# A change to a kernel

A Trainium2 kernel in Tile. Each change is traced through the code before it is run; then its result is given, and at the end why.

## The inputs

From the reference program:

~~~python
D_MODEL = 1024
BATCH = 1
SEQ = 256
DEPTH = 2
GRID_W = 64
CTX_LEN = 256
N_MIXERS = 2
N_MOD = 6
NORM_EPS = 1e-6
POS_BASE = 10000.0
RNN_WIDTH = 1280
RNN_HEADS = 5
RNN_BLOCK = RNN_WIDTH // RNN_HEADS
CONV_WIDTH = 4
CONV_PAD_LEFT = 2
CONV_PAD_RIGHT = CONV_WIDTH - 1 - CONV_PAD_LEFT
LRU_C = 8.0
LAMBDA_MIN = 0.9
LAMBDA_MAX = 0.999
SGU_WIDTH = 2048
SGU_HEADS = 8
SGU_GROUP = SGU_WIDTH // SGU_HEADS
CHUNK = 128
N_EXPERTS = 64
TOP_K = 8
N_GROUPS = 8
TOPK_GROUPS = 4
EXPERTS_PER_GROUP = N_EXPERTS // N_GROUPS
EXPERT_FF = 256
SHARED_FF = 256
ROUTED_SCALE = 2.5
MOE_BLOCK = 128
kernel_name = 'hybrid_rglru_sgu_moe_dit'
_first_inputs = setup_inputs
_narrow_inputs = setup_inputs
~~~

The reference program's inputs, by name, type and shape:

~~~text
x: float32 [1, 256, 1024]
c: float32 [1, 1024]
ctx: float32 [1, 256, 1024]
c_ctx: float32 [1024]
ada_w: float32 [2, 1024, 6144]
ada_b: float32 [2, 6144]
mix_norm_g: float32 [2, 1024]
ffn_norm_g: float32 [2, 1024]
a_w_in: float32 [1, 1024, 2560]
a_conv_w: float32 [1, 4, 1280]
a_conv_b: float32 [1, 1280]
a_gate_r_w: float32 [1, 2, 5, 256, 256]
a_gate_r_b: float32 [1, 2, 1280]
a_gate_i_w: float32 [1, 2, 5, 256, 256]
a_gate_i_b: float32 [1, 2, 1280]
a_lambda: float32 [1, 2, 1280]
a_w_out: float32 [1, 1280, 1024]
b_w_in: float32 [1, 1024, 4096]
b_ln_g: float32 [1, 2048]
b_ln_b: float32 [1, 2048]
b_w_s: float32 [1, 8, 128, 128]
b_b_s: float32 [1, 8, 128]
b_w_out: float32 [1, 2048, 1024]
router_w: float32 [2, 1024, 64]
router_b: float32 [2, 64]
moe_w_gu: float32 [2, 64, 1024, 512]
moe_w_down: float32 [2, 64, 256, 1024]
shared_w_gu: float32 [2, 1024, 512]
shared_w_down: float32 [2, 256, 1024]
final_norm_g: float32 [1024]
~~~

## The kernel

This version passes the check below. Parts that the changes do not touch are left out, as marked.

~~~python
from collections import deque
from contextlib import ExitStack
import numpy as np
import concourse.bass as bass
import concourse.tile as tile
from concourse import mybir
from concourse.bass import ds
F32 = mybir.dt.float32
F32R = mybir.dt.float32r
BF = mybir.dt.bfloat16
I32 = mybir.dt.int32
AF = mybir.ActivationFunctionType
OP = mybir.AluOpType
AX = mybir.AxisListType
P = 128
D = 1024
KD = 8
T = 256
# ... lines 19 to 28 left out
LATE_FILL = sum(map(sum, FILL)) - 24
# ... lines 30 to 41 left out
    for kind in BATCHES:
# ... lines 43 to 49 left out
    assert not any(v for u, v in by.items() if u)
# ... lines 51 to 79 left out
        out.append([(p, q) for n in (new[0], top, new[1]) for p in range(2) for q in n]
                   + [(2, q) for n in (new[0], top, new[1]) for q in n])
    return out
BATCH_TILES = batch_tiles()
COLS = {}
def make_consts():
# ... lines 86 to 89 left out
        parts.append(np.ascontiguousarray(a, dtype=np.float32))
    i = np.arange(P)
    put("ident", np.eye(P))
    put("ltri", (i[:, None] < i[None, :]).astype(np.float32))
# ... lines 94 to 109 left out
CONSTS = make_consts()
def make_pe():
# ... lines 112 to 119 left out
    both = [e.reshape(-1, 4, P).transpose(2, 1, 0).reshape(P, -1) for e in (er, ec)]
    return np.ascontiguousarray(np.concatenate(both, axis=1).astype(np.float32))
def prep(i):
    g = {k: np.asarray(v) for k, v in i.items()}
    def col(a):
        return a.reshape(-1, P).T
    o = {}
    o["x"] = g["x"].reshape(T, KD, P).transpose(2, 1, 0)
    o["ctx"] = g["ctx"].reshape(T, KD, P).transpose(2, 1, 0)
    o["c"] = col(g["c"])
    o["cc"] = col(g["c_ctx"])
# ... lines 131 to 136 stand in the diff
    o["fin_g"] = col(g["final_norm_g"])
    o["a_in"] = g["a_w_in"].reshape(8, P, 10, 2, P).transpose(2, 1, 3, 0, 4).reshape(10, P, 2048)
    o["a_in"][5] = o["a_in"][5].reshape(P, 2, 2, 512).transpose(0, 2, 1, 3).reshape(P, 2048)
    o["a_cw"] = g["a_conv_w"].reshape(4, 10, P).transpose(2, 0, 1)
    o["a_cb"] = col(g["a_conv_b"])
    o["a_rb"] = g["a_gate_r_b"].reshape(2, 10, P).transpose(2, 0, 1)
    o["a_ib"] = g["a_gate_i_b"].reshape(2, 10, P).transpose(2, 0, 1)
    o["a_lam"] = g["a_lambda"].reshape(2, 10, P).transpose(2, 0, 1)
    for n in "ri":
        o["a_g" + n] = g[f"a_gate_{n}_w"].reshape(2, 5, 2, P, 2, P).transpose(1, 3, 4, 0, 2, 5).reshape(5, P, 2, 512)
    aw = g["a_w_out"].reshape(10, P, 8, P)
    o["a_o1"] = aw[:8].reshape(8, P, 4, 2, P).transpose(2, 1, 3, 0, 4).reshape(4, P, 2048)
    o["a_o2"] = aw[8:].transpose(1, 0, 2, 3).reshape(P, 2048)
    bw = g["b_w_in"].reshape(D, 4096)
    o["b_u"] = bw[:, :2048].reshape(2, 4, P, 4, 512).transpose(3, 0, 2, 1, 4).reshape(8, P, 2048)
    o["b_v"] = bw[:, 2048:].reshape(2, 4, P, 4, 512).transpose(3, 0, 2, 1, 4).reshape(8, P, 2048)
    o["b_out"] = g["b_w_out"].reshape(16, P, 8, P).transpose(2, 1, 0, 3).reshape(8, P, 2048)
    o["b_lg"] = g["b_ln_g"].reshape(1, 2048)
    o["b_lb"] = g["b_ln_b"].reshape(1, 2048)
    o["b_ws"] = g["b_w_s"].reshape(8, P, P).transpose(2, 0, 1)
    o["b_bs"] = g["b_b_s"].reshape(8, P).T
    o["r_w"] = g["router_w"].reshape(2, 8, P, 64).transpose(2, 0, 1, 3)
    o["r_b"] = g["router_b"].reshape(1, 128)
    o["m_gu"] = g["moe_w_gu"].reshape(128, 2, 4, P, 512).transpose(0, 1, 3, 2, 4).reshape(128, 2, P, 2048)
    o["m_dn"] = g["moe_w_down"].reshape(128, 2, P, 2, 512).transpose(0, 2, 3, 1, 4).reshape(128, P, 2048)
    o["s_gu"] = g["shared_w_gu"].reshape(2, 2, 4, P, 512).transpose(0, 1, 3, 2, 4).reshape(2, 2, P, 2048)
    o["s_dn"] = g["shared_w_down"].reshape(2, 2, P, 2, 512).transpose(0, 2, 3, 1, 4).reshape(2, P, 2048)
    o = {k: np.ascontiguousarray(v) for k, v in o.items()}
    o["pe"] = make_pe()
    o["cst"] = CONSTS
    return o
LOAD, LATE = 2.92, 0.5
COST = dict(step=1.3, down2=2.6, ready=1.5, half=3.65, half4=4.6, side=1.0, scatter=3.5, flip=0.25, gather=1.75, down=3.65)
class Stream:
    def __init__(self, nc):
        self.nc = nc
        self.loads, self.tiles, self.where = [], [], []
        self.slots = deque()
        self.freed, self.taken = set(), 0
# ... lines 176 to 183 left out
    def add(self, name, fn, need=None):
# ... lines 185 to 201 left out
    def reserve(self, name):
        n = self.taken
        self.taken += 1
        assert self.loads[n][0] == name, (self.loads[n][0], name)
        return n
    def tile(self, n):
        self.pump()
        assert n < len(self.tiles), (n, self.loads[n][0])
        return self.tiles[n]
    def free(self, n):
        self.freed.add(n)
        self.since[self.where[n]] = self.now
        self.slots.append(self.where[n])
        self.pump()
def build(nc, tc, a, dbg=None):
    es = ExitStack()
    with es:
        pp = es.enter_context(tc.tile_pool(name="pp", bufs=1))
# ... lines 220 to 225 left out
def _body(nc, tc, a, pp, rp, ps, ps1, dr, dbg):
    V, S, G, PE = nc.vector, nc.scalar, nc.gpsimd, nc.tensor
    st = Stream(nc)
    def mm(out, lhsT, rhs, start, stop):
        PE.matmul(out, lhsT, rhs, start=start, stop=stop, skip_group_check=True)
    def mm3(out, wh, wl, xh, xl, start, stop):
        mm(out, wh, xh, start, False)
        mm(out, wh, xl, False, False)
        mm(out, wl, xh, False, stop)
    def bank(shape=(P, 512)):
        return ps.tile(list(shape), F32, name="b")
    def bcast_row(src, n, off=0):
        return bass.AP(tensor=src.tensor, offset=src.offset + off, ap=[[0, P], [1, n]])
# ... lines 239 to 241 left out
    def w(name, ap, need=None, parts=None):
        def fn(t):
            if parts is None:
                nc.sync.dma_start(t[:, :ap.shape[-1]], ap)
            else:
                tv = t.rearrange("p (j g c) -> p j g c", j=2, g=2)
# ... lines 248 to 255 stand in the diff
    for h in range(5):
        for e in [x for p in zip("ACB", FILL[h]) for x in p]:
            if isinstance(e, str):
                plan0.append((e, h))
            else:
                plan0 += [("F", nf + i) for i in range(e)]
# ... lines 262 to 268 stand in the diff
            w("gate", None, parts=[a["a_gr"][i], a["a_gi"][i]])
        elif kind == "C":
            w("a_in", a["a_in"][i])
        elif kind == "O":
            w("a_out", a["a_o1"][i])
        elif kind == "Q":
            w("a_out", a["a_o2"])
        elif kind == "F":
            l, c, k = fillers[i]
            w("ada", a["ada_w"][l, c, k])
    orders = {}
    def moe_loads(l):
        for part, q in [x for b in BATCH_TILES for x in b]:
            def fn(t, q=q, part=part, l=l):
# ... lines 283 to 285 left out
                if part < 2:
                    src = a["m_gu"][ds(e, 1), part]
                else:
                    src = a["m_dn"][ds(e, 1)]
                nc.sync.dma_start(t, src.rearrange("o p f -> (o p) f"))
            st.add(f"m{part}", fn, ("order", l))
    def ffn_loads(l):
        for i in range(2):
            w("s_gu", a["s_gu"][l, i])
        if l == 0:
            for k in range(LATE_FILL, 8):
                w("ada", a["ada_w"][1, 1, k])
        else:
            for k in range(4):
                w("ada", a["ada_h"][1, k])
# ... lines 301 to 317 left out
    cst = pp.tile([P, CONSTS.shape[1]], F32, name="cst")
# ... lines 319 to 321 left out
    xT = pp.tile([P, 8, T], F32, name="xT")
    def small(name, shape, src):
        t = pp.tile([P] + shape, F32, name=name)
        S.dma_start(t, src)
        return t
    C = {k: cst[:, o:o + n] for k, (o, n) in COLS.items()}
    ident = C["ident"]
    adab = pp.tile([P, 2, 6, 8], F32, name="adab")
    mixg = pp.tile([P, 2, 8], F32, name="mixg")
    onesf = pp.tile([P, P], F32, name="onesf")
    V.memset(onesf, 1.0)
# ... lines 333 to 338 left out
    for v in range(2):
        S.activation(out=stat[:, :, v], in_=ccs[:, v, :], func=AF.Silu)
    mod = pp.tile([P, 2, 6, 8], F32, name="mod")
    modc = pp.tile([P, 2, 8], F32, name="modc")
    identb = pp.tile([P, P], BF, name="identb")
    ltrib = pp.tile([P, P], BF, name="ltrib")
    rs_d = pp.tile([P, 2, P], F32, name="rs_d")
    later = {}
    def late_small():
        later["ffng"] = small("ffng", [2, 8], a["ffn_g"])
        later["fing"] = small("fing", [8], a["fin_g"])
        later["s2"] = pp.tile([P, 8], F32, name="s2")
        later["rb"] = pp.tile([P, 2, 64], F32, name="rb")
        S.dma_start(later["rb"].rearrange("p l e -> p (l e)"), bcast_row(a["r_b"], 128))
    def warm(func):
        S.activation(out=warm_t, in_=warm_t, func=func)
    ada_ps = {}
    def ada_mm(n, k, p):
        t = st.tile(n)
        for j in range(4):
            mm(p[32 * j:32 * j + 32, :], stat[:, k, :], t[:, 512 * j:512 * (j + 1)], k == 0, k == 7)
        st.free(n)
    def ada_done(l, c, p, tmp, name, bufs):
        r = tmp.tile([P, 512], F32, name=name, bufs=bufs)
        V.transpose(out=r, in_=p)
# ... lines 364 to 378 stand in the diff
        V.tensor_tensor(out=mod[:, 1, v, :], in0=r.rearrange("p (b r) -> p b r", b=8)[:, :, 0], in1=adab[:, 1, v, :], op=OP.add)
    def ada_step(l, c, k, tmp):
        if k == 0:
            ada_ps[l, c] = bank() if (l, c) == (1, 1) else ps1.tile([P, 512], F32, name="s")
        ada_mm(st.reserve("ada"), k, ada_ps[l, c])
        if k == 7:
            ada_done(l, c, ada_ps[l, c], tmp, "hf", 4)
    def scale_of(out, sc, g):
        V.scalar_tensor_tensor(out=out, in0=sc, scalar=1.0, in1=g, op0=OP.add, op1=OP.mult)
    def rsqrt(m, n):
# ... lines 389 to 391 left out
        V.tensor_scalar(out=q.bitcast(I32), in0=m.bitcast(I32), scalar1=1, scalar2=None, op0=OP.logical_shift_right)
        V.tensor_scalar(out=h, in0=m, scalar1=-0.5, scalar2=None, op0=OP.mult)
        V.tensor_scalar(out=y.bitcast(I32), in0=q.bitcast(I32), scalar1=-1, scalar2=0x5F3759DF, op0=OP.mult, op1=OP.add)
        cols = [slice(i, i + 1) for i in range(n)]
        for _ in range(3):
# ... lines 397 to 401 left out
    def root(m, y):
        q = pp.tile([P, 2], F32, name="rq_r")
        V.reciprocal(out=q, in_=m)
        S.activation(out=y, in_=q, func=AF.Sqrt)
        V.scalar_tensor_tensor(out=m, in0=m, scalar=-0.5, in1=y, op0=OP.mult, op1=OP.mult)
        V.tensor_tensor(out=m, in0=m, in1=y, op=OP.mult)
        V.scalar_tensor_tensor(out=y, in0=m, scalar=1.5, in1=y, op0=OP.add, op1=OP.mult)
    def rstd_of(p, n, out):
        m = pp.tile([P, n], F32, name=f"rs_m{n}")
        V.tensor_scalar(out=m, in0=p, scalar1=1.0 / D, scalar2=EPS, op0=OP.mult, op1=OP.add)
        if n == 4:
            y = rsqrt(m, n)
        else:
            y = pp.tile([P, n], F32, name="rq_y2")
            root(m, y)
        def spread():
            for i in range(n):
                V.tensor_scalar(out=rs_d[:, i % 2, :], in0=ident, scalar1=y[:, i:i + 1], scalar2=None, op0=OP.mult)
                mm(out[:, i * P:(i + 1) * P], onesf, rs_d[:, i % 2, :], i == 0, True)
        return y, spread
    def splitter(tmp, tiles, eng, bufs=4):
        out = []
        def get(q):
            while len(out) < min(q + 3, 4 * len(tiles)):
                i, c = divmod(len(out), 4)
                t = st.tile(tiles[i])[:, 512 * c:512 * c + 512]
                hi = tmp.tile([P, 512], F32R, name="wh", bufs=bufs)
                lo = tmp.tile([P, 512], F32R, name="wl", bufs=bufs)
                S.copy(out=hi, in_=t)
                eng(i, c).tensor_tensor(out=lo, in0=t, in1=hi.bitcast(F32), op=OP.subtract)
                out.append((hi, lo))
                if c == 3:
                    st.free(tiles[i])
            return out[max(q, 0)]
        return get
    def cut(parts, c):
        return [x[:, c * P:c * P + P] for x in parts]
    class Tail:
        def __init__(self, tmp, l, gain, rw, name, bufs, per=2, some=6):
# ... lines 441 to 450 left out
            if rw is not None:
                s2 = later["s2"]
# ... lines 453 to 466 left out
        def square(self, dt):
            n = self.per
            if dt % n == 0:
                self.q = self.tmp.tile([P, n, T], F32, name=self.name, bufs=self.bufs)
            q = self.q[:, dt % n, :]
            S.activation(out=q, in_=xT[:, dt, :], func=AF.Square)
# ... lines 473 to 476 left out
            self.pend.append((dt, q))
        def flush(self):
            if self.router:
                for k, q in self.pend:
                    for tt in range(2):
                        self._mm(self.rt[:, tt, :], xT[:, k, tt * P:(tt + 1) * P], self.rws[:, k, :], k == 7)
            for k, q in self.pend:
                if k < self.some - 1:
                    continue
                if k < self.some:
                    q = self.acc
                for tt in range(2):
                    self._mm(self.ss[:, tt:tt + 1], q[:, tt * P:(tt + 1) * P], onesf[:, 0:1], k == 7)
            self.pend = []
    def mixer0(rx):
      with tc.tile_pool(name="m0", bufs=1) as mp, tc.tile_pool(name="m0t", bufs=2) as tp:
        h0t = [rx.tile([P, 4, 512], F32R, name=f"wx{i}") for i in range(4)]
        def h0(x, k):
            return h0t[2 * x + k // 4][:, k % 4, :]
# ... lines 496 to 501 left out
        rb_ = mp.tile([P, 2, 10], F32, name="rb_")
        ib_ = mp.tile([P, 2, 10], F32, name="ib_")
        lam = mp.tile([P, 2, 10], F32, name="lam")
        pe = tp.tile([P, 272], F32, name="T", bufs=2)
        cx = [tp.tile([P, 4, T], F32, name="I", bufs=2) for _ in range(2)]
        nc.sync.dma_start(pe, a["pe"])
        for k in (0, 4):
# ... lines 509 to 520 stand in the diff
            V.tensor_tensor(out=xv, in0=xv, in1=e, op=OP.add)
        p = bank()
        qx = tp.tile([P, 8, T], F32, name="us", bufs=1)
        qc = [tp.tile([P, 4, T], F32, name="uc", bufs=2) for _ in range(2)]
        for half in range(2):
            for k in (0, 4):
# ... lines 527 to 546 stand in the diff
        s0 = mp.tile([P, 2, 10], F32, name="s0")
        s1 = mp.tile([P, 2, 10], F32, name="s1")
# ... lines 549 to 601 stand in the diff
            us = tp.tile([P, 2, 2, 512], F32R, name="us", bufs=1)
            ucs[h] = uc, us
            def conv(i, p):
                ft = 2 * h + i
                pv = p.rearrange("p (s t) -> p s t", s=2)
                o = uc[:, i]
                S.activation(out=o, in_=pv, func=AF.Identity, scale=cw[:, 2, ft:ft + 1], bias=cb[:, ft:ft + 1])
                for kk, (d0, d1, s0_, s1_) in ((0, (2, T, 0, T - 2)), (1, (1, T, 0, T - 1)), (3, (0, T - 1, 1, T))):
                    V.scalar_tensor_tensor(out=o[:, :, d0:d1], in0=pv[:, :, s0_:s1_], scalar=cw[:, kk, ft:ft + 1],
                                           in1=o[:, :, d0:d1], op0=OP.mult, op1=OP.add)
                of = o.rearrange("p s t -> p (s t)")
                V.tensor_copy(out=us[:, 0, i, :], in_=of)
                V.tensor_tensor(out=us[:, 1, i, :], in0=of, in1=us[:, 0, i, :].bitcast(F32), op=OP.subtract)
# ... lines 615 to 625 stand in the diff
            for jt in range(2):
                ft = 2 * h + jt
                ta, te, ti = (tp.tile([P, 2, 512], F32, name=n, bufs=2) for n in ("T", "Tt", "I"))
                for g in range(2):
                    for d in range(2):
                        p = bank()
                        for k in range(2):
                            mm3(p, *cut(wq(q + 2 * jt + g), 2 * d + k), us[:, 0, k, :], us[:, 1, k, :], k == 0, k == 1)
                        S.activation(out=(ta, ti)[g][:, d, :], in_=p, func=AF.Tanh, scale=0.5, bias=(rb_, ib_)[g][:, d, ft:ft + 1])
                if jt:
                    wq(q + 5)
                for d in range(2):
                    n1, n2 = nz[:, d, ft:ft + 1], nz2[:, d, ft:ft + 1]
                    S.activation(out=te[:, d, :], in_=ta[:, d, :], func=AF.Tanh, scale=n1, bias=n1)
                    S.activation(out=ta[:, d, :], in_=ta[:, d, :], func=AF.Exp, scale=n2, bias=n2)
# ... lines 641 to 645 left out
                held.append((h, jt, y, ta, te, ti))
        def B_end(h, jt, y, ta, te, ti):
            S.activation(out=te, in_=te, func=AF.Sqrt, scale=-0.25)
# ... lines 649 to 651 left out
            for d in range(2):
                r_, s_, i_ = ta[:, d, :], te[:, d, :], ti[:, d, :]
                rv = (lambda z: z[:, ::-1]) if d else (lambda z: z)
                V.tensor_tensor_scan(rv(s_[:, T:]), rv(r_[:, T:]), rv(i_[:, T:]), 0.0, OP.mult, OP.add)
                last = T if d else 2 * T - 1
                dst = s_[:, :T] if d else y[:, jt, :]
                V.tensor_tensor_scan(rv(dst), rv(r_[:, :T]), rv(i_[:, :T]), s_[:, last:last + 1], OP.mult, OP.add)
                if d:
                    V.tensor_tensor(out=y[:, jt, :], in0=y[:, jt, :], in1=dst, op=OP.add)
            if jt:
                if h < 4:
                    done.append(h)
                else:
                    gated(h)
        def Cg(i, q):
            p = bank()
            for j in range(2):
                for k in range(8):
                    mm3(p[:, j * T:(j + 1) * T], *cut(wq(q + 2 * j + k // 4), k % 4), h0(0, k)[:, :T], h0(1, k)[:, :T], k == 0, k == 7)
# ... lines 671 to 677 stand in the diff
        def gated(h):
            yv, gv = ys.pop(h), gs.pop(h)
            hi, lo = (z[:, 2 * h:2 * h + 2, :] for z in (zh, zl))
            V.tensor_tensor(out=yv, in0=yv, in1=gv, op=OP.mult)
            (G if h < 4 else V).tensor_copy(out=hi, in_=yv)
            (G if h < 4 else V).tensor_tensor(out=lo, in0=yv, in1=hi.bitcast(F32), op=OP.subtract)
        def O(i, q):
            ob[i] = bank()
            if i == 0:
                release()
            for j in range(2):
                for f in range(8):
                    mm3(ob[i][:, j * T:(j + 1) * T], *cut(wq(q + 2 * j + f // 4), f % 4), zh[:, f, :], zl[:, f, :],
# ... lines 691 to 693 left out
        def Q(_, q):
            wq(q + 1)
            for i in range(4):
                for j in range(2):
                    for f in range(2):
                        mm3(ob[i][:, j * T:(j + 1) * T], *cut(wq(q + 2 * f + i // 2), 2 * i % 4 + j), zh[:, 8 + f, :], zl[:, 8 + f, :],
                            False, f == 1)
                tail.flush()
                for j in range(2):
                    tail.add(2 * i + j, ob[i][:, j * T:(j + 1) * T])
        tail = None
        for i, (kind, j) in enumerate(plan0):
            if kind == "F":
                l, c, k = fillers[j]
                ada_step(l, c, k, tp)
                wq(4 * sum(u < i for u in users) + 1)
                continue
            if kind == "O" and j == 0:
                tail = Tail(tp, 0, mod[:, 0, 2, :], rw, "hf", 4)
            if kind == "O" and j == 2:
                warm(AF.Sqrt)
# ... lines 715 to 722 stand in the diff
                    S.dma_start(rw, a["r_w"][:, 0])
                if j == 3:
                    V.tensor_scalar(out=later["rb"], in0=later["rb"], scalar1=0.5, scalar2=None, op0=OP.add)
                if j == 4:
                    st.grow(rx, "wx", 4)
        tail.flush()
        return tail
    def mixer1(tail):
      rsb = bank()
      _, spread = rstd_of(tail.ss, 2, rsb)
      warm(AF.Gelu_apprx_tanh)
      ada_p = bank()
      ada = [st.reserve("ada") for _ in range(4)]
      for i in range(MID1):
          ada_half(ada[i], i, ada_p)
      spread()
      for i in range(MID1, 4):
          ada_half(ada[i], i, ada_p)
      with tc.tile_pool(name="m1", bufs=1) as mp, tc.tile_pool(name="m1t", bufs=2) as tp:
        h1 = mp.tile([P, 2, 8, T], F32R, name="h1")
        s_ = mp.tile([P, 8], F32, name="s_")
        v = [mp.tile([P, 2, 512], F32, name="v", bufs=5) for _ in range(4)]
        u = mp.tile([P, 2, 2048], F32, name="u")
        scale_of(s_, mod[:, 1, 1, :], mixg[:, 1, :])
        f = u.rearrange("p a (k t) -> p (a k) t", t=T)
        def low(k):
            V.scalar_tensor_tensor(out=h1[:, 1, k, :], in0=f[:, k, :], scalar=mod[:, 1, 0, k:k + 1],
                                   in1=h1[:, 0, k, :].bitcast(F32), op0=OP.add, op1=OP.subtract)
        base = st.taken
        names = ["b_v"] * 8 + ["b_u"] * 8 + ["b_out"] * 8
        assert [st.reserve(n) for n in names] == list(range(base, base + 24))
        wq = splitter(tp, list(range(base, base + 24)), lambda i, c: G if i in (0, 8) else V)
        for k in range(8):
            V.scalar_tensor_tensor(out=f[:, k, :], in0=xT[:, k, :], scalar=s_[:, k:k + 1], in1=rsb[:, :T], op0=OP.mult, op1=OP.mult)
            S.activation(out=h1[:, 0, k, :], in_=f[:, k, :], func=AF.Identity, bias=mod[:, 1, 0, k:k + 1])
            if k:
                low(k - 1)
            if 0 < k < 5:
                wq(k - 3)
# ... lines 762 to 772 left out
        def proj(c, dst, after, mid=None):
            pb = [bank(), bank()]
            for k in range(8):
                if mid and k == MIDK:
                    mid()
                wts = wq(8 * c + k)
# ... lines 779 to 810 left out
        def spatial(c, tt):
            p = bank()
            for i in range(2):
                g = 2 * c + i
                mm(p[:, 256 * i:256 * i + 256], ws[:, g, :], v[c][:, tt, 256 * i:256 * i + 256], i == 0, True)
# ... lines 816 to 821 left out
        def turn(c, tt, z):
            if c not in zl:
                zl[c] = mp.tile([P, 4, T], F32R, name="v", bufs=5)
            p = bank()
            for j in range(4):
                PE.transpose(p[:, j * P:(j + 1) * P], z[:, j * P:(j + 1) * P], ident)
# ... lines 828 to 832 left out
        for c in range(4):
            for tt in range(2):
                pend.append((c, tt, spatial(c, tt)))
# ... lines 836 to 839 left out
        warm(AF.Sqrt)
        tl = Tail(tp, 1, mod[:, 1, 2, :], rw, "z", 4)
        for dt in range(8):
            p = bank()
            for f in range(16):
                mm3(p[:, :T], *cut(wq(64 + 4 * dt + f // 4), f % 4), zh[:, f, :], zl[f // 4][:, f % 4, :], f == 0, f == 15)
            tl.flush()
            tl.add(dt, p[:, :T])
        tl.flush()
# ... lines 849 to 856 stand in the diff
        hl = mp.tile([P, 8, T], F32R, name="hl")
        def into_x(d, y):
            V.scalar_tensor_tensor(out=xT[:, d, :], in0=y, scalar=mod[:, l, 5, d:d + 1], in1=xT[:, d, :], op0=OP.mult, op1=OP.add)
        ups = deque()
        def up(n):
            for _ in range(n):
                if ups:
                    fn, tile_, cost = ups.popleft()
                    if tile_ is not None:
                        st.now = max(st.now, min(st.arrival(tile_), 1e8))
                    fn()
                    st.now += cost
        def until(tiles):
            while ups:
# ... lines 871 to 873 left out
                n = ups[0][1]
                if t < 1e8 and n is not None and st.arrival(n) >= t:
                    break
                up(1)
            st.now = max(st.now, max(st.arrival(n) for n in tiles))
        def lower(i, c):
            return V if c % 2 else G
# ... lines 881 to 899 stand in the diff
            hi, lo = [], []
            def ready():
                hi.append(tp.tile([P, 2, T], F32R, name="fh", bufs=1))
                lo.append(tp.tile([P, 2, T], F32R, name="fl", bufs=1))
                fv = f[0].rearrange("p (k t) -> p k t", k=2)
                if gate is not None:
                    p = bank()
                    mm(p[:, :T], gate.to_broadcast([P, P]), agt[0], True, True)
# ... lines 908 to 910 left out
                wq(-1)
            def step(c):
                pb2 = [bank(), bank()]
                for k in range(2):
                    wts = wq(2 * c + k)
                    for d in range(4):
                        mm3(pb2[d // 2][:, T * (d % 2):T * (d % 2) + T], *cut(wts, d), hi[0][:, k, :], lo[0][:, k, :], k == 0 and d % 2 == 0, k == 1)
                for d in range(4):
                    into_x(4 * c + d, pb2[d // 2][:, T * (d % 2):T * (d % 2) + T])
            ups.append((ready, n, COST["ready"]))
            ups.extend([(lambda c=c: step(c), n, COST["down2"]) for c in range(2)])
        agt = []
        st.dma = st.now
        st.due = [min(x, st.now) for x in st.due]
        sgu = [st.reserve("s_gu") for _ in range(2)]
        if l == 0:
            ada = {k: st.reserve("ada") for k in range(LATE_FILL, 8)}
            ada_p = ada_ps[1, 1]
            for k in range(LATE_FILL, MIDF):
                ada_mm(ada[k], k, ada_p)
        else:
            ada = [st.reserve("ada") for _ in range(4)]
            ada_p = bank()
            for i in range(2):
                ada_half(ada[i], i, ada_p)
        ngu = [[st.reserve("n_gu") for _ in range(2)] for _ in range(NAT)]
        sdn = st.reserve("s_dn")
        ndn = [st.reserve("n_dn") for _ in range(NAT)]
        prev = (over_all(sgu, lambda i, c: G if i == 0 and c < 2 else lower(i, c)), sdn, None)
        for e in range(NAT):
            f = over_all(ngu[e])
            all_down(*prev)
# ... lines 943 to 948 stand in the diff
        S.activation(out=sc, in_=sc, func=AF.Tanh, scale=0.5)
        spread()
        if l == 0:
            for k in range(MIDF, 8):
                ada_mm(ada[k], k, ada_p)
        else:
            for i in range(2, 4):
                ada_half(ada[i], i, ada_p)
        rsc = tp.tile([P, 512], F32, name="fl", bufs=1)[:, :T]
        S.copy(out=rsc, in_=rsb[:, :T])
        hT = tp.tile([P, 8, T], F32, name="Y", bufs=2)
        def h_part(k):
            G.tensor_tensor(out=hT[:, k, :], in0=xT[:, k, :], in1=rsc, op=OP.mult)
            S.activation(out=hT[:, k, :], in_=hT[:, k, :], func=AF.Identity, scale=s2[:, k:k + 1], bias=mod[:, l, 3, k:k + 1])
            S.copy(out=hh[:, k, :], in_=hT[:, k, :])
        def h_low(k):
            (G if k < 3 else V).tensor_tensor(out=hl[:, k, :], in0=hT[:, k, :], in1=hh[:, k, :].bitcast(F32), op=OP.subtract)
        for k in range(4):
            h_part(k)
            if k:
                h_low(k - 1)
# ... lines 970 to 972 left out
        V.scalar_tensor_tensor(out=sel, in0=sc, scalar=0.5, in1=rb[:, l, :].unsqueeze(1).to_broadcast([P, 2, 64]), op0=OP.mult, op1=OP.add)
        gm = mp.tile([P, 2, 8, 8], F32, name="gm")
        for tt in range(2):
# ... lines 976 to 978 left out
        V.tensor_tensor(out=gs, in0=gm[:, :, :, 0], in1=gm[:, :, :, 1], op=OP.add)
        m8 = mp.tile([P, 2, 8], F32, name="m8")
        for tt in range(2):
# ... lines 982 to 984 left out
        for tt in range(2):
            V.match_replace(out=kp[:, tt, :], in_to_replace=m8[:, tt, :], in_values=gs[:, tt, :], imm_value=-3e38)
        V.tensor_scalar(out=kp, in0=kp, scalar1=-2e38, scalar2=-1e30, op0=OP.is_gt, op1=OP.mult)
        selv = sel.rearrange("p t (g e) -> p (t g) e", g=8)
        V.tensor_tensor(out=selv, in0=selv, in1=kp.rearrange("p t g -> p (t g)").unsqueeze(2).to_broadcast([P, 16, 8]), op=OP.add)
        m8b = mp.tile([P, 2, 8], F32, name="m8b")
        mk = mp.tile([P, 2, 64], F32, name="mk")
        for tt in range(2):
            V.max(out=m8b[:, tt, :], in_=sel[:, tt, :])
            V.match_replace(out=mk[:, tt, :], in_to_replace=m8b[:, tt, :], in_values=sel[:, tt, :], imm_value=-3e38)
        V.tensor_scalar(out=mk, in0=mk, scalar1=-2e38, scalar2=None, op0=OP.is_le)
        mb = mp.tile([P, 2, 2, 64], BF, name="mb")
# ... lines 997 to 1003 stand in the diff
        for tt in range(2):
            mm(ncol, mb[:, tt].rearrange("p c e -> p (c e)"), onesb[:, 0:1], tt == 0, tt == 1)
        for tt in range(2):
            mm(nrow, onesb, mb[:, tt, 0, :], False, tt == 1)
        mm(pos[:, 0, :], ltrib, mb[:, 0, 0, :], False, True)
        mm(pos[:, 1, :], ltrib, mb[:, 1, 0, :], False, False)
        mm(pos[:, 1, :], onesb, mb[:, 0, 0, :], False, True)
# ... lines 1011 to 1014 left out
        V.tensor_scalar(out=kc, in0=ncol, scalar1=64.0, scalar2=C["kcol"], op0=OP.mult, op1=OP.add)
        kr = mp.tile([P, 64], F32, name="kr")
        V.scalar_tensor_tensor(out=kr, in0=nrow, scalar=64.0, in1=C["krow"], op0=OP.mult, op1=OP.add)
        junk = rs_d[:, 0, :]
        rank = mp.tile([P, 1], F32, name="rank")
        V.scalar_tensor_tensor(out=junk[:, :64], in0=kr, scalar=kc, in1=onesf[:, :64], op0=OP.is_gt, op1=OP.mult, accum_out=rank)
        pb = mp.tile([P, 128], F32, name="pb")
        V.scalar_tensor_tensor(out=pb, in0=C["rk"], scalar=rank, in1=C["blk"], op0=OP.is_equal, op1=OP.mult)
        po = bank()
        mm(po[0:1, 0:64], C["ecol"][0:64, :], pb[0:64, 0:64], True, True)
        order = mp.tile([1, 64], I32, name="order")
        V.tensor_scalar(out=order, in0=po[0:1, 0:64], scalar1=float(64 * l), scalar2=None, op0=OP.add)
        orders[l] = order
        st.ready.add(("order", l))
        st.now = st.dma = max(st.now, st.dma)
        st.pump()
        V.tensor_scalar(out=sc, in0=sc, scalar1=0.5, scalar2=0.5, op0=OP.mult, op1=OP.add)
        V.tensor_copy(out=nc_, in_=ncol)
        V.scalar_tensor_tensor(out=ag[:, :, 0:64], in0=pos, scalar=1.0, in1=mk, op0=OP.add, op1=OP.mult)
        for tt in range(2):
            V.scalar_tensor_tensor(out=ag[:, tt, 64:], in0=sc[:, tt, :], scalar=1.0, in1=mk[:, tt, :],
                                   op0=OP.mult, op1=OP.mult, accum_out=gsum[:, tt:tt + 1])
        V.reciprocal(out=gsum, in_=gsum)
        for tt in range(2):
            V.tensor_scalar(out=ag[:, tt, 64:], in0=ag[:, tt, 64:], scalar1=gsum[:, tt:tt + 1], scalar2=2.5, op0=OP.mult, op1=OP.mult)
        dump(f"ag{l}", ag)
        pt = bank()
        for tt in range(2):
            PE.transpose(pt[:, tt * P:(tt + 1) * P], ag[:, tt, :], ident)
        agt.append(mp.tile([P, T], F32, name="agt"))
        V.tensor_copy(out=agt[0], in_=pt[:, :T])
        for k in range(6, 8):
# ... lines 1047 to 1060 stand in the diff
        V.tensor_copy(out=aqt, in_=p1[:, :T])
        for tt in range(2):
# ... lines 1063 to 1069 stand in the diff
        V.tensor_copy(out=flag, in_=pf[0:1, 0:1])
        def overflow():
            fv = nc.values_load(flag[0:1, 0:1], min_val=0, max_val=64)
            with tc.If(fv > 0):
                pg = bank()
                mm(pg[0:64, :T], ident[:, 64:128], agt[0], True, True)
# ... lines 1076 to 1081 left out
                with tc.For_i(0, E, 1) as r:
# ... lines 1083 to 1085 left out
                    pq = [bank() for _ in range(2)]
                    for i in range(2):
                        nc.sync.dma_start(wo, a["m_gu"][ds(r + 64 * l, 1), i].rearrange("o p f -> (o p) f"))
                        for k in range(4):
                            for f in range(4):
                                mm(pq[f // 2][:, T * (f % 2):T * (f % 2) + T], wo[:, 512 * k + f * P:512 * k + f * P + P], hT[:, 4 * i + k, :],
                                   i + k + f % 2 == 0, i == 1 and k == 3)
                    pv = [p.rearrange("p (k t) -> p k t", k=2) for p in pq]
                    S.activation(out=fv, in_=pv[0], func=AF.Silu)
# ... lines 1095 to 1097 left out
                    for dt in range(8):
                        p = bank()
                        for k in range(2):
                            mm(p[:, :T], wo[:, 1024 * (dt // 4) + 512 * k + dt % 4 * P:1024 * (dt // 4) + 512 * k + dt % 4 * P + P], fv[:, k, :], k == 0, k == 1)
# ... lines 1102 to 1104 left out
            s = tp.tile([P, 2, 256], F32R, name="S", bufs=2)
# ... lines 1106 to 1152 left out
        def gate_up(g, ks=range(8)):
# ... lines 1154 to 1159 left out
            for k in ks:
                for q, j, o, wd in rr:
                    mm(p[o:o + wd, :], xg[:, k, b0 + o:b0 + o + wd], st.tile(wt[q][k // 4])[:, 512 * (k % 4):512 * (k % 4) + 512], k == 0, k == 7)
# ... lines 1163 to 1180 left out
        def down(g):
# ... lines 1182 to 1184 left out
            for c in range(2):
                p = bank()
                for k in range(2):
                    for q, j, o, wd in rr:
                        mm(p[o:o + wd, :], o_[:, k, o:o + wd], st.tile(wt[q][2])[:, 1024 * c + 512 * k:1024 * c + 512 * k + 512], k == 0, k == 1)
                hi = y[:, 0, 512 * c:512 * c + 512]
                S.activation(out=hi, in_=p, func=AF.Copy, scale=gts[g])
# ... lines 1192 to 1197 left out
        def scatter(b, tl=None):
            for d2 in range(4):
                p = bank()
                for i in range(2):
                    for n in range(4):
                        g = 2 * b + n // 2
                        mm(p[:, 256 * i:256 * i + 256], ys[g][:, n % 2, (2 * d2 + i) * P:(2 * d2 + i + 1) * P], STs[g], n == 0, n == 3)
# ... lines 1205 to 1211 left out
        def spend(what):
            st.now += COST[what]
        build_s(0)
        for tt in range(2):
            for half in range(2):
                p = bank()
                for k in range(4):
                    PE.transpose(p[:, k * P:(k + 1) * P], hT[:, 4 * half + k, tt * P:(tt + 1) * P], ident)
# ... lines 1220 to 1226 stand in the diff
        spend("gather")
        overflow()
        for b in range(NB):
            g0, g1 = 2 * b, 2 * b + 1
# ... lines 1231 to 1236 left out
            for i, g in enumerate((g0, g1)):
                qs = sorted({u[0] for u in GROUPS[g]})
                for part in range(2):
                    until([wt[q][part] for q in qs])
                    gate_up(g, range(4 * part, 4 * part + 4))
                    spend("half4" if len(qs) == 4 else "half")
# ... lines 1243 to 1258 left out
        up(len(ups))
        tl = Tail(tp, l, None, None, "xg", 1, 8, SOME)
        warm(AF.Sqrt)
# ... lines 1262 to 1277 left out
        for tt in range(2):
# ... lines 1279 to 1285 left out
    with tc.tile_pool(name="rx", bufs=1) as rx:
        tail = mixer0(rx)
        tail = moe(0, tail)
        dump("x1", xT)
        tail = mixer1(tail)
# ... lines 1291 to 1305 left out
~~~

## The check

Each version is built for the chip and then run in the instruction-level simulator with its race detector on. The run must end, and the outputs must be finite and agree with the reference within bounds. A version can fail by a data race, a semaphore race, a deadlock, NaN or inf, wrong values, a read of memory that it has not written, or a refusal by the build. The simulator fills memory that was never written with NaN and refuses most reads of bytes that still belong to an earlier tile. Tile gives a tile its slot at its first write; tiles of one tag take their slots in the order in which the code first writes them, while other ready work may be reordered; a deadlock over slots is found when the kernel is built. The race detector takes semaphore waits and drains, with what follows from them, as order. Queue order serves between TensorE's matmuls and transposes, except in the row-tile case below; on another engine it does not order a compute instruction's write after an earlier compute instruction's read, whatever the distance. It also counts as data races, when nothing orders them, two engines on one PSUM bank and 32-partition quadrant, reads included; two matmuls from different row tiles of one tiling mode into one bank and quadrant; and two Pool instructions in which different Q7 cores both read or both write the same 16 partitions, the cores being counted from each operand's start partition. A wait on an engine's compute instruction covers its earlier compute instructions. Most reads of SBUF or PSUM bytes last written under another tensor's name are refused, padding included.

## Change 1, to the kernel above

~~~diff
--- before.py
+++ after.py
@@ -131,6 +131,8 @@
     o["ada_w"] = g["ada_w"].reshape(2, 8, P, 3, 2, 8, 4, 32).transpose(0, 3, 1, 2, 6, 4, 5, 7).reshape(2, 3, 8, P, 2048)
     o["ada_h"] = (g["ada_w"][1].reshape(4, 2, P, 3, 2, 8, 4, 32)[:, :, :, 2].transpose(3, 0, 2, 1, 5, 4, 6)
                   .reshape(2, 4, P, 2048))
+    o["ada_0"] = (g["ada_w"][0].reshape(4, 2, P, 3, 2, 2, 4, 4, 32)[:, :, :, 0].transpose(4, 0, 2, 1, 6, 3, 5, 7)
+                  .reshape(2, 4, P, 2048))
     o["ada_b"] = g["ada_b"].reshape(2, 6, 8, P).transpose(3, 0, 1, 2)
     o["mix_g"] = g["mix_norm_g"].reshape(2, 8, P).transpose(2, 0, 1)
     o["ffn_g"] = g["ffn_norm_g"].reshape(2, 8, P).transpose(2, 0, 1)
@@ -248,8 +250,11 @@
                 for o, q in enumerate(parts):
                     nc.sync.dma_start(tv[:, :, o, :], q)
         st.add(name, fn, need)
-    for k in range(8):
-        w("ada", a["ada_w"][0, 0, k])
+    for i in range(4):
+        w("ada", a["ada_0"][0, i])
+    w("a_in", a["a_in"][5])
+    for i in range(4):
+        w("ada", a["ada_0"][1, i])
     ada_q = [(0, 1), (0, 2), (1, 0)]
     fillers = [(l, c, k) for l, c in ada_q for k in range(8)] + [(1, 1, k) for k in range(LATE_FILL)]
     plan0, nf = [], 0
@@ -262,7 +267,7 @@
                 nf += e
     assert nf == len(fillers)
     plan0 += [("O", i) for i in range(4)] + [("Q", 0)]
-    for kind, i in plan0:
+    for kind, i in plan0[1:]:
         if kind == "A":
             w("a_in", a["a_in"][5 + i])
         elif kind == "B":
@@ -364,15 +369,19 @@
         r = r.rearrange("p (b r) -> p b r", b=16)
         V.tensor_tensor(out=mod[:, l, 2 * c:2 * c + 2, :], in0=r[:, :, 0].rearrange("p (v k) -> p v k", v=2),
                         in1=adab[:, l, 2 * c:2 * c + 2, :], op=OP.add)
-        if l == 0 and c == 0:
-            V.tensor_tensor(out=modc, in0=r[:, :, 1].rearrange("p (v k) -> p v k", v=2),
-                            in1=adab[:, 0, 0:2, :], op=OP.add)
     def ada_half(n, i, p):
         t = st.tile(n)
         for k in range(2):
             for j in range(4):
                 mm(p[32 * j:32 * j + 32, :256], stat[:, 2 * i + k, :], t[:, 1024 * k + 256 * j:1024 * k + 256 * j + 256], i + k == 0, i + k == 4)
         st.free(n)
+    def ada_first_done(hf, p, tmp):
+        r = tmp.tile([P, 512], F32, name="hf", bufs=4)[:, :256]
+        V.transpose(out=r, in_=p[:, :256])
+        r = r.rearrange("p (v k r) -> p v k r", v=2, k=4)
+        ks = slice(4 * hf, 4 * hf + 4)
+        for x, to in ((0, mod[:, 0, 0:2, ks]), (1, modc[:, :, ks])):
+            V.tensor_tensor(out=to, in0=r[:, :, :, x], in1=adab[:, 0, 0:2, ks], op=OP.add)
     def ada_half_done(v, p, tmp, name, bufs):
         r = tmp.tile([P, 512], F32, name=name, bufs=bufs)[:, :256]
         V.transpose(out=r, in_=p[:, :256])
@@ -509,12 +518,12 @@
             nc.sync.dma_start(xT[:, k:k + 4], a["x"][:, k:k + 4])
         for k in (0, 4):
             nc.sync.dma_start(cx[k // 4], a["ctx"][:, k:k + 4])
-        S.dma_start(cst, a["cst"])
-        S.dma_start(adab, a["ada_b"])
-        S.dma_start(mixg, a["mix_g"])
+        nc.sync.dma_start(cst, a["cst"])
+        nc.sync.dma_start(adab, a["ada_b"])
+        nc.sync.dma_start(mixg, a["mix_g"])
         st.grow(rp, "wr", RING)
         for t_, n_ in ((cw, "a_cw"), (cb, "a_cb"), (rb_, "a_rb"), (ib_, "a_ib"), (lam, "a_lam")):
-            S.dma_start(t_, a[n_])
+            nc.sync.dma_start(t_, a[n_])
         for half, e in ((0, pe[:, :16].rearrange("p (k r) -> p k r", k=4).unsqueeze(3).to_broadcast([P, 4, 4, 64])),
                         (1, pe[:, 16:].rearrange("p (k c) -> p k c", k=4).unsqueeze(2).to_broadcast([P, 4, 4, 64]))):
             xv = xT[:, 4 * half:4 * half + 4, :].rearrange("p k (r c) -> p k r c", r=4)
@@ -527,21 +536,16 @@
                 q = qc[k // 4] if half else qx[:, k:k + 4]
                 S.activation(out=q, in_=cx[k // 4] if half else xT[:, k:k + 4, :], func=AF.Square)
                 for i in range(4):
-                    mm(p[:, half * T:(half + 1) * T], onesf, q[:, i, :], half == 0 and k + i == 0, k + i == 7)
+                    for tt in range(2):
+                        mm(p[:, 2 * half + tt:2 * half + tt + 1], q[:, i, tt * P:(tt + 1) * P], onesf[:, 0:1], half + k + i + tt == 0, k + i == 7)
         rsb = bank()
-        pc = mp.tile([P, 4], F32, name="pc")
-        for i in range(4):
-            V.scalar_tensor_tensor(out=rs_d[:, 0, :], in0=p[:, i * P:(i + 1) * P], scalar=1.0, in1=ident, op0=OP.mult, op1=OP.mult,
-                                   accum_out=pc[:, i:i + 1])
-        _, spread = rstd_of(pc, 4, rsb)
-        for k in range(3):
-            ada_step(0, 0, k, tp)
+        _, spread = rstd_of(p[:, 0:4], 4, rsb)
         spread()
         xn = [tp.tile([P, 4, T], F32, name="Tt", bufs=2) for _ in range(2)]
         xn, cx = ([z[k // 4][:, k % 4, :] for k in range(8)] for z in (xn, cx))
-        for half, src, dst in ((0, [xT[:, k, :] for k in range(8)], xn), (1, cx, cx)):
-            for k in range(8):
-                V.tensor_tensor(out=dst[k], in0=src[k], in1=rsb[:, half * T:(half + 1) * T], op=OP.mult)
+        for ks in (range(4), range(4, 8)):
+            for half, src, dst, k in [(0, xT, xn, k) for k in ks] + [(1, cx, cx, k) for k in ks]:
+                V.tensor_tensor(out=dst[k], in0=src[k] if half else src[:, k, :], in1=rsb[:, half * T:(half + 1) * T], op=OP.mult)
         nz = mp.tile([P, 2, 10], F32, name="nz")
         nz2 = mp.tile([P, 2, 10], F32, name="nz2")
         s0 = mp.tile([P, 2, 10], F32, name="s0")
@@ -549,53 +553,41 @@
         s2 = mp.tile([P, 2, 10], F32, name="s2")
         S.activation(out=s0, in_=lam, func=AF.Abs)
         S.activation(out=s0, in_=s0, func=AF.Exp, scale=-1.0)
-        for k in range(3, 8):
-            ada_step(0, 0, k, tp)
         sx = mp.tile([P, 8], F32, name="sx")
         sc = mp.tile([P, 8], F32, name="sc")
-        scale_of(sx, mod[:, 0, 1, :], mixg[:, 0, :])
-        scale_of(sc, modc[:, 1, :], mixg[:, 0, :])
         def split_eng(i, c):
             kind, j = plan0[users[i]]
             return G if kind in "ACOB" else V
         users = [i for i, e in enumerate(plan0) if e[0] != "F"]
-        base = st.taken
-        wq = splitter(tp, [base + i for i in users], split_eng)
-        for k in range(8):
-            if k in range(1, 5):
-                wq(k - 3)
-            for half, src, s_, b_ in ((0, xn, sx, mod[:, 0, 0, :]), (1, cx, sc, modc[:, 0, :])):
-                S.activation(out=h0(0, k)[:, half * T:(half + 1) * T], in_=src[k], func=AF.Identity,
-                             scale=s_[:, k:k + 1], bias=b_[:, k:k + 1])
+        base = 8
+        wq = splitter(tp, [4] + [base + i for i in users[1:]], split_eng)
+        def first_half(hf):
+            pa = bank()
+            for i in range(4):
+                ada_half(st.reserve("ada"), i, pa)
+            ada_first_done(hf, pa, tp)
+            ks = range(4 * hf, 4 * hf + 4)
+            kv = slice(4 * hf, 4 * hf + 4)
+            scale_of(sx[:, kv], mod[:, 0, 1, kv], mixg[:, 0, kv])
+            scale_of(sc[:, kv], modc[:, 1, kv], mixg[:, 0, kv])
+            for k in ks:
+                if 0 < k < 5:
+                    wq(k - 3)
+                for half, src, s_, b_ in ((0, xn, sx, mod[:, 0, 0, :]), (1, cx, sc, modc[:, 0, :])):
+                    S.activation(out=h0(0, k)[:, half * T:(half + 1) * T], in_=src[k], func=AF.Identity,
+                                 scale=s_[:, k:k + 1], bias=b_[:, k:k + 1])
+            fs = []
+            for k in ks:
+                f = tp.tile([P, 2, T], F32, name="hf", bufs=4)
+                for half, src, s_, b_ in ((0, xn, sx, mod[:, 0, 0, :]), (1, cx, sc, modc[:, 0, :])):
+                    V.tensor_scalar(out=f[:, half], in0=src[k], scalar1=s_[:, k:k + 1], scalar2=b_[:, k:k + 1], op0=OP.mult, op1=OP.add)
+                fs.append((k, f))
+                if len(fs) > 1:
+                    h_low(*fs[-2])
+            h_low(*fs[-1])
         def h_low(k, f):
             V.tensor_tensor(out=h0(1, k), in0=f.rearrange("p s t -> p (s t)"),
                                                    in1=h0(0, k).bitcast(F32), op=OP.subtract)
-        fs = []
-        for k in range(8):
-            f = tp.tile([P, 2, T], F32, name="hf", bufs=4)
-            for half, src, s_, b_ in ((0, xn, sx, mod[:, 0, 0, :]), (1, cx, sc, modc[:, 0, :])):
-                V.tensor_scalar(out=f[:, half], in0=src[k], scalar1=s_[:, k:k + 1], scalar2=b_[:, k:k + 1], op0=OP.mult, op1=OP.add)
-            fs.append(f)
-            if k:
-                h_low(k - 1, fs[k - 1])
-        h_low(7, fs[7])
-        V.tensor_scalar(out=s1, in0=s0, scalar1=2.0, scalar2=None, op0=OP.add)
-        V.reciprocal(out=s1, in_=s1)
-        V.tensor_tensor(out=s0, in0=s0, in1=s1, op=OP.mult)
-        V.tensor_tensor(out=s1, in0=s0, in1=s0, op=OP.mult)
-        nterm = 9
-        V.memset(s2, 1.0 / (2 * nterm + 1))
-        for i in range(nterm - 1, -1, -1):
-            V.tensor_tensor(out=s2, in0=s2, in1=s1, op=OP.mult)
-            V.tensor_scalar(out=s2, in0=s2, scalar1=1.0 / (2 * i + 1), scalar2=None, op0=OP.add)
-        V.tensor_tensor(out=s2, in0=s2, in1=s0, op=OP.mult)
-        V.tensor_scalar(out=s1, in0=lam, scalar1=0.0, scalar2=-2.0, op0=OP.min, op1=OP.mult)
-        V.scalar_tensor_tensor(out=nz, in0=s2, scalar=4.0, in1=s1, op0=OP.mult, op1=OP.add)
-        V.tensor_scalar(out=nz2, in0=nz, scalar1=-2.0, scalar2=None, op0=OP.mult)
-        for t_ in (rb_, ib_):
-            V.tensor_scalar(out=t_, in0=t_, scalar1=0.5, scalar2=None, op0=OP.mult)
-        V.tensor_copy(out=identb, in_=ident)
-        V.tensor_copy(out=ltrib, in_=C["ltri"])
         ucs = {}
         def A(h, q):
             uc = tp.tile([P, 2, 2, T], F32, name="uc", bufs=2)
@@ -615,11 +607,36 @@
             ps_ = [bank(), bank()]
             steps = [(i, k) for g in (0, 4) for k in range(g, g + 4) for i in range(2)] if h == 0 else [(i, k) for i in range(2) for k in range(8)]
             for i, k in steps:
+                if (h, i, k) == (0, 0, 4):
+                    yield
                 mm3(ps_[i], *cut(wq(q + (2 * (k // 4) + i if h == 0 else 2 * i + k // 4)), k % 4), h0(0, k), h0(1, k), k == 0, k == 7)
                 if k == 7:
                     wq(q + 3 + 2 * i)
                     conv(i, ps_[i])
                     release()
+        held, done = deque(), []
+        first_half(0)
+        assert st.reserve("a_in") == 4
+        a0 = A(0, 0)
+        next(a0)
+        first_half(1)
+        V.tensor_scalar(out=s1, in0=s0, scalar1=2.0, scalar2=None, op0=OP.add)
+        V.reciprocal(out=s1, in_=s1)
+        V.tensor_tensor(out=s0, in0=s0, in1=s1, op=OP.mult)
+        V.tensor_tensor(out=s1, in0=s0, in1=s0, op=OP.mult)
+        nterm = 9
+        V.memset(s2, 1.0 / (2 * nterm + 1))
+        for i in range(nterm - 1, -1, -1):
+            V.tensor_tensor(out=s2, in0=s2, in1=s1, op=OP.mult)
+            V.tensor_scalar(out=s2, in0=s2, scalar1=1.0 / (2 * i + 1), scalar2=None, op0=OP.add)
+        V.tensor_tensor(out=s2, in0=s2, in1=s0, op=OP.mult)
+        V.tensor_scalar(out=s1, in0=lam, scalar1=0.0, scalar2=-2.0, op0=OP.min, op1=OP.mult)
+        V.scalar_tensor_tensor(out=nz, in0=s2, scalar=4.0, in1=s1, op0=OP.mult, op1=OP.add)
+        V.tensor_scalar(out=nz2, in0=nz, scalar1=-2.0, scalar2=None, op0=OP.mult)
+        for t_ in (rb_, ib_):
+            V.tensor_scalar(out=t_, in0=t_, scalar1=0.5, scalar2=None, op0=OP.mult)
+        V.tensor_copy(out=identb, in_=ident)
+        V.tensor_copy(out=ltrib, in_=C["ltri"])
         def B(h, q):
             uc, us = ucs.pop(h)
             y = ys[h] = tp.tile([P, 2, T], F32, name="hf", bufs=4)
@@ -671,7 +688,6 @@
             gs[i] = tp.tile([P, 2, T], F32, name="hf", bufs=4)
             S.activation(out=gs[i].rearrange("p f t -> p (f t)"), in_=p, func=AF.Gelu_apprx_tanh)
         ob = {}
-        held, done = deque(), []
         def release():
             if held:
                 B_end(*held.popleft())
@@ -715,8 +731,12 @@
             if kind == "B":
                 while done:
                     gated(done.pop())
+            if i == 0:
+                for _ in a0:
+                    pass
+                continue
             n = st.reserve({"A": "a_in", "C": "a_in", "B": "gate", "O": "a_out", "Q": "a_out"}[kind])
-            {"A": A, "B": B, "C": Cg, "O": O, "Q": Q}[kind](j, 4 * users.index(n - base))
+            deque({"A": A, "B": B, "C": Cg, "O": O, "Q": Q}[kind](j, 4 * users.index(n - base)) or (), 0)
             if kind == "C":
                 if j == 1:
                     late_small()
@@ -849,8 +869,6 @@
         return tl
     def moe(l, tail):
       rsb = bank()
-      rstd, spread = rstd_of(tail.ss, 2, rsb)
-      warm(AF.Silu)
       with tc.tile_pool(name=f"e{l}", bufs=1) as mp, tc.tile_pool(name=f"e{l}t", bufs=2) as tp:
         rb, s2 = later["rb"], later["s2"]
         hh = mp.tile([P, 8, T], F32R, name="hh")
@@ -881,19 +899,18 @@
         def over_all(ns, eng=None):
             wq = splitter(tp, ns, eng or lower, 3)
             f, p = [], []
-            def step(k):
-                if k == 0:
+            def step(k, x):
+                if k + x == 0:
                     p.extend(ps1.tile([P, 512], F32, name="s") for _ in range(2))
                 wts = wq(k)
-                for x in range(2):
-                    for j in range(2):
-                        mm3(p[x][:, T * j:T * j + T], *cut(wts, 2 * x + j), hh[:, k, :], hl[:, k, :], k == 0 and j == 0, k == 7)
-                if k == 7:
+                for j in range(2):
+                    mm3(p[x][:, T * j:T * j + T], *cut(wts, 2 * x + j), hh[:, k, :], hl[:, k, :], k == 0 and j == 0, k == 7)
+                if k + x == 8:
                     f.append(tp.tile([P, 512], F32, name="hf", bufs=2))
                     S.activation(out=f[0], in_=p[0], func=AF.Silu)
                     V.tensor_tensor(out=f[0], in0=f[0], in1=p[1], op=OP.mult)
             ups.append((lambda: wq(-1), ns[0], 0.0))
-            ups.extend([(lambda k=k: step(k), ns[min(k + 2, 7) // 4], COST["step"]) for k in range(8)])
+            ups.extend([(lambda k=k, x=x: step(k, x), ns[min(k + 2, 7) // 4], COST["step"] / 2) for k in range(8) for x in range(2)])
             return f
         def all_down(f, n, gate):
             wq = splitter(tp, [n], lower, 3)
@@ -943,6 +960,8 @@
             prev = (f, ndn[e], ident[:, 64 + e:65 + e])
         all_down(*prev)
         up(1)
+        rstd, spread = rstd_of(tail.ss, 2, rsb)
+        warm(AF.Silu)
         sc = mp.tile([P, 2, 64], F32, name="sc")
         for tt in range(2):
             V.scalar_tensor_tensor(out=sc[:, tt, :], in0=tail.rt[:, tt, :], scalar=rstd[:, tt:tt + 1], in1=tail.csh, op0=OP.mult, op1=OP.add)
@@ -997,7 +1016,6 @@
         V.tensor_copy(out=mb, in_=mk.unsqueeze(2).to_broadcast([P, 2, 2, 64]))
         if l == 0:
             ada_done(1, 1, ada_p, tp, "hf", 2)
-        up(1)
         pc = bank()
         pos = pc[:, 0:128].rearrange("p (t e) -> p t e", t=2)
         nrow, ncol = pc[:, 128:192], pc[:, 192:193]
@@ -1047,14 +1065,14 @@
             h_part(k)
         for k in range(3, 8):
             h_low(k)
-        up(2)
+        up(4)
         if l:
             ada_half_done(5, ada_p, tp, "hf", 2)
         cape = mp.tile([P, 1], F32, name="cape")
         V.scalar_tensor_tensor(out=junk[:, :64], in0=pb[:, :64], scalar=1.0, in1=C["cap"], op0=OP.mult, op1=OP.mult, accum_out=cape)
         over = mp.tile([P, 1], F32, name="over")
         V.tensor_tensor(out=over, in0=nc_, in1=cape, op=OP.is_gt)
-        up(1)
+        up(2)
         p1, p2 = bank(), bank()
         mm(p1[:, :T], pb, agt[0], True, True)
         aqt = mp.tile([P, T], BF, name="aqt")
@@ -1063,7 +1081,7 @@
             mm(p2[:, tt * P:(tt + 1) * P], agt[0][:, tt * P:(tt + 1) * P], pb, tt == 0, True)
         agq = mp.tile([P, 2, 128], F32, name="agq")
         V.tensor_copy(out=agq, in_=p2[:, :T].rearrange("p (t q) -> p t q", t=2))
-        up(1)
+        up(2)
         pf = bank()
         mm(pf[0:1, 0:1], over[0:64, :], onesf[0:64, 0:1], True, True)
         flag = mp.tile([1, 1], I32, name="flag")
@@ -1220,7 +1238,7 @@
                 hi = xt[:, 0, tt, 512 * half:512 * half + 512]
                 S.copy(out=hi, in_=p)
                 V.tensor_tensor(out=xt[:, 1, tt, 512 * half:512 * half + 512], in0=p, in1=hi.bitcast(F32), op=OP.subtract)
-        up(2)
+        up(4)
         gather(0, 0)
         gather(0, 1)
         spend("gather")
~~~

### Trace

1. Hunks in order.
 - `prep`: new `ada_0`, shape (2, 4, P, 2048).
 - Load list: four `ada`, `a_in[5]`, four `ada`; then `plan0[1:]`.
 - `ada_done` loses its `modc` write; `ada_first_done` is new (tag "hf", `mod`, `modc`).
 - Eight constant and parameter DMAs move from the Scalar queue to the Sync queue.
 - Square sums become [P,1] matmuls into columns 0 to 3 of `p`; `pc` goes; normalisation runs by halves.
 - `first_half(hf)` replaces `ada_step(0, 0, k)`; `A` becomes a generator; the lambda arithmetic moves later.
 - The dispatch drains generators with `deque(..., 0)`.
 - `moe`: `rstd_of` and `warm` move; `over_all` steps are halved; one `up(1)` goes and the four later counts double.

2. Layout of `ada_0`. The input reshape has 4·2·128 = 1024 rows and 3·2·2·4·4·32 = 6144 columns. After `[:, :, :, 0]` the axes are (i, k, p, v, hf, kk, j, r). `transpose(4, 0, 2, 1, 6, 3, 5, 7)` gives (hf, i, p, k, j, v, kk, r), and 2·4·2·4·32 = 2048. `ada_half` reads `t[:, 1024 * k + 256 * j:...+256]`, which is exactly (v, kk, r) for one k and j. Its row is 2i+k, matching `stat[:, 2 * i + k, :]`.

3. Transposed result. Row 32j+x, column (v, kk, r) of `pa` becomes partition 32j+r, column (v, kk, x). `rearrange("p (v k r) -> p v k r", v=2, k=4)` followed by index x gives [P,2,4], as do `mod[:, 0, 0:2, ks]`, `modc[:, :, ks]` and `adab[:, 0, 0:2, ks]`. x = 0 and 1 are the two silu columns written by `stat[:, :, v]`. Start fires at i+k = 0, once for each of four column quadrants; stop fires at i+k = 4, which only i=3, k=1 reaches. Columns outside 0..255 are not read.

4. Load numbering. Indices 0–3 and 5–8 are `ada`; 4 is `a_in`. `plan0[0]` is ("A", 0), since zip starts with "A". Entry i ≥ 1 is load 9 + (i−1) = 8 + i, so `base = 8` agrees. `first_half(0)` reserves 0..3, `assert st.reserve("a_in") == 4` holds, `first_half(1)` reserves 5..8, and plan entry 1 then reserves 9. `n - base` gets i back. For i=0 the loop drains `a0` and continues without reserving.

5. Is load 4 present when split early? In `first_half(0)` `wq(-2)`, `wq(-1)`, `wq(0)` call `st.tile(4)` after `ada_half` freed 0..3, so at least those slots can carry it. At `next(a0)`, `wq(1)` makes the fourth chunk and frees 4. No fifth chunk is made then: q=0, k<4 asks only for 0 and 1. `first_half(1)` calls `wq(1)`, a no-op. After resuming, `wq(2)` makes chunk 4 in the slot of chunk 0, whose eight-step reads are all already emitted. By then loads 0..8 are freed, as many as before the first look at the second user in the old order.

6. Generator order. `next(a0)` stops at (0, 0, 4), before `conv` or `release`, so the later definition of `release` is not met. `h_low`, `ucs` and `held` exist before use. Steps for k 0..3 read `h0(0, k)` and `h0(1, k)`, both written for 0..3 by `first_half(0)`, including `h_low(*fs[-1])`. Steps 4..7 follow `first_half(1)`. `A` for h > 0 never yields and `deque(gen, 0)` runs it; functions returning None fall to `()`.

7. Slots there. "hf" with 4 buffers sees r, f0..f3, r, f4..f7: each new write waits only for earlier Vector readers already in program order. `uc` and `us` are named at `next(a0)` but first written in `conv`, after `qx` and `qc` were read by matmuls. "b" banks are first written p, rsb, pa, ps_[0], ps_[1], pa; p, rsb and the first pa have all their readers earlier, so only the two accumulators stay live beside the last pa. Their groups occupy different banks, so the interleaved `start` does not clear their bits; the Trainium skill's PSUM page gives the bank and written quadrants as the cleared region.

8. Square sums. lhsT is `q[:, i, tt*P:...]` [128,128], rhs `onesf[:, 0:1]`, output [128,1]. Only the first matmul has start, so columns 1..3 find clear bits and overwrite, then accumulate 8 terms. Columns 0,1 are x and 2,3 the context, matching `spread`'s `out[:, i * P:(i + 1) * P]`. `rstd_of` reads one PSUM input on Vector, which is legal. All four columns are written.

9. Normalisation: `src[k] if half else src[:, k, :]` indexes the list `cx` or the tensor `xT` correctly; `cx` in place is elementwise. All eight are done before `first_half`.

10. DMA move. The Sync queue gets `cst`, `adab`, `mixg` before the ring loads and the small ones after; ring loads go to fresh slots, so nothing ahead waits on what stands behind. Do readers follow? `ident` is first read in `spread`, `cw` in `conv`, `lam` in the Abs activation, all after their DMAs in the code, and Tile adds the waits.

11. `moe` `rstd_of`. `tail.ss` is now read after the early `ada` matmuls, next to the read of `tail.rt`. Tail's allocation lines are left out. Could a longer-held bank deadlock? Only `up(1)`, which is `wq(-1)`, runs from `ups` in between, with no bank; one `ada` bank may be written. `tail.rt` lives through that span in the kernel above too, and `rsb` is first written in the later `spread`. `rstd` is first used in the `sc` line, after its new place.

12. Halved steps. `k + x == 0` only at (0,0), `k + x == 8` only at (7,1). The second `wq(k)` adds no chunk. With 3 buffers chunk k+2 displaces k−1, whose x=1 reads were emitted earlier in the queue. Start at k=0, j=0 for each x is one per bank. The tile `p[1]` is first written in the next item; no other "s" write stands between in the printed code.

13. Counts of `up`. Afterwards 4+2+2+4 = 12 half-steps run: k = 0..5, where k = 0..6 ran before. `wq(5)` already makes chunk 7 and frees the second `s_gu` tile, so ring state before the gather agrees. The first step now comes after all `h_part` and `h_low`, so `hh` and `hl` are written. The model in `until` is partly left out.

14. Weighing. No changed access was found unordered or misindexed. The riskiest is the early split of load 4 between the two halves, closed by `base = 8` with `[4] + [base + i for i in users[1:]]` and the frees in `ada_half`. What remains unseen is the stream's pump and Tail's banks. The forecast is that the version passes.

Verdict before the run: it passes the check (chance of passing: 86 in 100).

### Result

The version passed the check.

## Why change 1 passed

A near version was refused by the build:

~~~text
AssertionError: tensor_tensor partition size mismatch: AP[0] has 128 partitions, AP[1] has 256 partitions
  line 1322, in kernel: build(nc, tc, aps)
  line 227, in build: _body(nc, tc, a, pp, rp, ps, ps1, dr, dbg)
  line 1306, in _body: tail = mixer0(rx)
  line 549, in mixer0: V.tensor_tensor(out=dst[k], in0=src[k], in1=rsb[:, half * T:(half + 1) * T], op=OP.mult)
~~~

From that version to this one:

~~~diff
--- before.py
+++ after.py
@@ -546,6 +546,5 @@
         for ks in (range(4), range(4, 8)):
             for half, src, dst, k in [(0, xT, xn, k) for k in ks] + [(1, cx, cx, k) for k in ks]:
-                src = src[k] if half else src[:, k, :]
-                V.tensor_tensor(out=dst[k], in0=src[k], in1=rsb[:, half * T:(half + 1) * T], op=OP.mult)
+                V.tensor_tensor(out=dst[k], in0=src[k] if half else src[:, k, :], in1=rsb[:, half * T:(half + 1) * T], op=OP.mult)
         nz = mp.tile([P, 2, 10], F32, name="nz")
         nz2 = mp.tile([P, 2, 10], F32, name="nz2")
~~~

The normalisation loop is the easy place to break. `src` is the whole tensor `xT` when `half` is 0 and the list `cx` when it is 1, so the two need different indexing, once each. The line that keeps it right is `in0=src[k] if half else src[:, k, :]`. It gives [128, 256] either way, as `dst[k]` has and as the slice `rsb[:, half * T:(half + 1) * T]` covers.

The near version first rebound `src = src[k] if half else src[:, k, :]` and then still passed `in0=src[k]`. On the first trip (half 0, k 0) `src` is already `xT[:, 0, :]`, shape [128, 256]. The second index takes away the partition axis and leaves the 256 token columns in front. That is the message's "AP[1] has 256 partitions" beside 128. The rule that both operands need the same partition count comes from the message.

The two versions printed differ only there, so the run pins this line.

The regrouping by halves also holds: both groups of four k are normalised before `first_half(0)` reads `xn` and `cx`. There the `[4]` in `[4] + [base + i for i in users[1:]]` gives the early load its number 4, and `base = 8` numbers the later ones from 9. The pass shows this in the simulator only; a chip run is not run.

The trace in hindsight. The forecast was right. Step 9 decided the place where the near version failed: it checked that `src[k] if half else src[:, k, :]` indexes list and tensor correctly.

Step 5 has one false phrase, "chunk 0, whose eight-step reads are all already emitted". Chunk 0 serves i=0 with k 0 to 3, four steps; the eight steps before the `yield` share chunks 0 and 1. The conclusion stands.

Steps 10, 11 and 13 rested partly on left-out lines: the stream's growth, Tail's banks and the model in `until`. The pass settles in the build and the simulator that no deadlock or race arises from them.

To carry over. When a loop is rewritten to take either a tensor or a list of tiles as its source, write out the operand's shape for the first trip of each kind and check that it is indexed exactly once, with the partition axis still in front.
